# A change to a kernel

A Trainium2 kernel in raw Bass. Each change is traced through the code before it is run; then its result is given, and at the end why.

## The inputs

From the reference program:

~~~python
D_MODEL = 1024
BATCH = 1
SEQ = 256
DEPTH = 4
GRID_W = 64
CTX_LEN = 256
N_MIXERS = 3
N_A = (DEPTH + 2) // 3
N_B = (DEPTH + 1) // 3
N_C = DEPTH // 3
SSM_EXPAND = 2
SSM_D_INNER = SSM_EXPAND * D_MODEL
SSM_HEAD_DIM = 64
SSM_HEADS = SSM_D_INNER // SSM_HEAD_DIM
SSM_STATE = 128
SSM_GROUPS = 8
SSM_CONV = 5
SSM_CHUNK = 128
SSM_BC_DIM = SSM_GROUPS * SSM_STATE
SSM_CONV_DIM = SSM_D_INNER + 2 * SSM_BC_DIM
SSM_IN_DIM = SSM_D_INNER + SSM_CONV_DIM + 2 * SSM_HEADS
ATTN_HEADS = 16
ATTN_KV_HEADS = 4
ATTN_HEAD_DIM = 64
ATTN_WIDTH = ATTN_HEADS * ATTN_HEAD_DIM
ATTN_KV_WIDTH = ATTN_KV_HEADS * ATTN_HEAD_DIM
ATTN_IN_DIM = ATTN_WIDTH + 2 * ATTN_KV_WIDTH + ATTN_WIDTH
ATTN_Q_BLOCK = 128
ROPE_THETA = 10000.0
POOL_WIDTH = 2 * D_MODEL
POOL_WINDOWS = (2, 4, 8, 16)
POOL_GROUPS = len(POOL_WINDOWS)
POOL_GROUP_DIM = POOL_WIDTH // POOL_GROUPS
DEEPNORM_ALPHA = (2 * DEPTH) ** 0.25
DEEPNORM_BETA = (8 * DEPTH) ** -0.25
LN_EPS = 1e-5
RMS_EPS = 1e-6
F32 = jnp.float32
~~~

The reference program's inputs, by name, type and shape:

~~~text
x: float32 [1, 256, 1024]
c: float32 [1, 1024]
ctx: float32 [1, 256, 1024]
c_ctx: float32 [1024]
mod_w: float32 [4, 1024, 3072]
mod_b: float32 [4, 3072]
ln_g: float32 [4, 1024]
ln_b: float32 [4, 1024]
ssm_w_in: float32 [2, 1024, 6208]
ssm_conv_w: float32 [2, 5, 4096]
ssm_conv_b: float32 [2, 4096]
ssm_dt_bias: float32 [2, 2, 32]
ssm_a_log: float32 [2, 2, 32]
ssm_d: float32 [2, 32]
ssm_norm_g: float32 [2, 2048]
ssm_w_out: float32 [2, 2048, 1024]
attn_w_in: float32 [1, 1024, 2560]
attn_q_norm: float32 [1, 64]
attn_k_norm: float32 [1, 64]
attn_w_out: float32 [1, 1024, 1024]
pool_w_in: float32 [1, 1024, 4096]
pool_group_w: float32 [1, 4, 512, 512]
pool_scale: float32 [1, 2048]
pool_w_out: float32 [1, 2048, 1024]
~~~

## The kernel

This version passes the check below. Parts that the changes do not touch are left out, as marked.

~~~python
import math
def backbone(nc, ins, out, depth=4):
    import concourse.bass as bass
    from concourse import mybir
    from contextlib import ExitStack
    F32, F32R = mybir.dt.float32, mybir.dt.float32r
    ACT, ALU = mybir.ActivationFunctionType, mybir.AluOpType
    ds = bass.ds
    D = ins["x"].shape[2]
    KT = D // 128
    NT = 4
    TOK = NT * 128
    SEG = TOK // 2
    DI = ins["ssm_norm_g"].shape[1]
    HEADS = ins["ssm_d"].shape[1]
    GRP = 8
    HG = HEADS // GRP
    PH = DI // HEADS
    GW = HG * PH
# ... lines 20 to 26 left out
    AW, KVW = NH * HD, NKV * HD
    PW = ins["pool_w_out"].shape[1]
    PGW = PW // 4
# ... lines 30 to 33 left out
    def sb(name, shape, dt=F32, at=ctx):
        return at.enter_context(nc.sbuf_tensor(name, shape, dt))
    def sem(name):
        return ctx.enter_context(nc.semaphore(name))
# ... lines 38 to 42 left out
    w_lo = sb("w_lo", [128, WS, UNIT], F32R)
# ... lines 44 to 49 stand in the diff
    ident = sb("ident", [128, 128])
    upto = sb("upto", [128, 128])
# ... lines 52 to 58 stand in the diff
    mam = ExitStack()
    cum_b = sb("cum_b", [128, NT, 2, HG, 128], at=mam)
# ... lines 61 to 64 left out
    mam = ExitStack()
    xc = sb("xc", [128, 4, TOK], at=mam)
    ys = sb("ys", [128, 16, TOK], at=mam)
    mam.close()
    yh4 = sb("yh4", [128, 4, TOK], F32R)
    ylo = sb("ylo", [128, 16, TOK], F32R)
    mam = ExitStack()
# ... lines 72 to 89 stand in the diff
    vv = sb("vv", [128, NT, KVW], at=mam)
# ... lines 91 to 100 left out
    mam = ExitStack()
# ... lines 102 to 110 left out
    mam = ExitStack()
    rows = sb("rows", [128, 5, 128], at=mam)
    mam.close()
    hf1 = sb("hf1", [128, KT, 128])
    ps = ctx.enter_context(nc.psum_tensor("ps", [128, 8, 512], F32))
# ... lines 116 to 122 stand in the diff
    head_full = [sem(f"head_full{q}") for q in range(4)]
    c_loaded, hf_d = sem("c_loaded"), sem("hf_d")
    par_loaded, par_turned, par_done = sem("par_loaded"), sem("par_turned"), sem("par_done")
    const_done, in_loaded, out_stored = sem("const_done"), sem("in_loaded"), sem("out_stored")
    tail_d = sem("tail_d")
# ... lines 128 to 134 left out
        def wait(self, engine, back=0):
            engine.wait_ge(self.sem, self.n - back)
    def last_layer(L):
        return L == DEEP - 1
    def out_tiles(L):
        return [2, 3] if last_layer(L) else [0, 1, 2, 3]
# ... lines 141 to 156 left out
        if key in W_PLACED:
# ... lines 158 to 168 left out
    HEAD_SUMS, HEAD_UNITS = 2, 16
    def mods_until(L, n=None):
        return sum(len(MOD_SUMS[l]) for l in range(L)) + (len(MOD_SUMS[L]) if n is None else n)
# ... lines 172 to 174 left out
    def step_sum(L, i):
        todo = [(0, 2), (0, 3)] + [(1, n) for n in range(len(MOD_SUMS[1]))] if L == 0 and depth > 1 else []
        return todo[i - 1] if 1 <= i <= len(todo) else None
# ... lines 178 to 185 left out
    for L in range(depth):
# ... lines 187 to 238 left out
    def load_item(key, slot):
        dst = raw[:, slot, :]
        L, what, i, a = key
        j = L // 3
        d = dst.rearrange("p (k n) -> p k n", n=256)
        half = slice(4 * a, 4 * a + 4)
# ... lines 245 to 249 left out
        if L % 3 == 0:
# ... lines 251 to 257 left out
            c0 = (DI if what == "x" else 0) + GW * i
        elif L % 3 == 1:
            w = ins["attn_w_in"][j]
            c0 = {"q": 256 * i, "k": AW, "v": AW + KVW, "g": AW + 2 * KVW + 256 * i}[what]
        else:
# ... lines 263 to 267 left out
            c0 = (0 if what == "u" else PW) + PGW * g + 256 * t
        return [(d, w_in_view(w, c0, 256, 4 * a, 4 * a + 4))]
# ... lines 270 to 285 stand in the diff
        if L % 3 == 0:
            names = " ".join((SSD_PE, SSD_ACT, SSD_DVE, SSD_POOL)).split()
            s["cum_loaded"] = cum_loaded
            s["cum_stored"] = sem(f"cum_stored{L}")
            s["dtpar_loaded"] = sem(f"dtpar_loaded{L}")
# ... lines 291 to 301 left out
        s["base"]["resid_d"] = 2 * sum(len(out_tiles(l + 1)) for l in range(L))
# ... lines 303 to 309 left out
        L, what, i, a = key
# ... lines 311 to 313 left out
                return (s["out_p"], i + 1) if i + 1 < chunks(L) else (s["acc_p"], len(out_tiles(L)) + last_layer(L))
# ... lines 315 to 329 left out
        if key in IS_EARLY:
            c = early_chunk(key)
            return [ylo[:, c + 2 * a:c + 2 * a + 2, :].rearrange("p c n -> p (c n)") for a in range(2)]
        if key in IS_LATE:
# ... lines 334 to 339 left out
    def w_place_free(eng, key):
        if key in IS_EARLY:
            s = lay[key[0] - 1]
            if key[0] == 2 and IS_EARLY[key] < 2:
                eng.wait_ge(s["sc_p"], 2 * 6 * NKV)
# ... lines 345 to 351 stand in the diff
        r = R_OF[key]
# ... lines 353 to 355 left out
        act.activation(hi, w_shaped(key, raw[:, r % RS, :], width), ACT.Copy).then_inc(hi_done, 1)
# ... lines 357 to 361 left out
        if key not in IS_LATE:
# ... lines 363 to 390 left out
    def project(pe, o, key, t, done, t0=0, t1=TOK):
# ... lines 392 to 400 left out
        L, _, part, k = unit
# ... lines 402 to 415 left out
    def pe_mod_units(pe, L, n, units, b, col=0):
        for u in units:
            pe_mod_unit(pe, u, b, col, u[3] == MOD_SUMS[L][n][1], u[3] == MOD_SUMS[L][n][2] - 1)
    def head_place(u):
        flat = lambda t: t.rearrange("p c n -> p (c n)")
        if u < 8:
            return flat(ys[:, 2 * u:2 * u + 2, :])
        return (flat(xc[:, 0:2, :]), flat(xc[:, 2:4, :]), flat(y[:, :, :]),
                xw[:, 0:2, :, :].rearrange("p k d n -> p (k d n)"),
# ... lines 425 to 435 stand in the diff
            so_far = mine
        else:
            so_far = par[:, 0, 24 * L + KT * part:24 * L + KT * part + KT].unsqueeze(2).broadcast_to((128, KT, 2))
        dve.wait_ge(mod_turned, mods_until(L, n + 1))
        dve.tensor_tensor(mine, mod_t[:, :, 0:2], so_far, ALU.add).then_inc(mod_done, 1)
# ... lines 441 to 450 left out
    def y_done(L, g, name):
        ops = y_ops(L)
        return len(ops) * g + ops.index(name) + 1
# ... lines 454 to 471 left out
        j, kind = (0, n) if n < 4 else divmod(n + 2, 6)
# ... lines 473 to 476 left out
    def c_of(g):
        return xcc[:, :] if g % 2 else xc[:, 3, :]
    GATE_STEP = 4
    def ssd_project(pe, L, i, k):
        s = lay[L]
        t0 = SEG if last_layer(L) and k >= 3 else 0
        what = ("x", "bc", "z")[k // 2]
        proj_bank_free(pe, L, i, k)
        if i == 0 and k < 2:
            t0 = SEG
        project(pe, proj_bank(i, k), (L, what, i if k < 4 else i - 1), k % 2, s[what + "_p"], t0)
    def pe_turn_inputs(pe, L, g):
        s = lay[L]
        for t in range(3):
            pe.wait_ge(s["silu_a"], 4 * g + t + 1)
            if g:
# ... lines 493 to 500 stand in the diff
        for c in range(2 if last_layer(L) else 0, NT):
# ... lines 502 to 542 stand in the diff
    def n_chunks(L):
# ... lines 544 to 552 left out
    def pe_scan_lat(pe, L, g, mods=None):
        s = lay[L]
        pe.wait_ge(s["h_d"], 5 * g + 5)
# ... lines 556 to 569 stand in the diff
        mods = step_sum(L, i)
        units = units_of(*mods) if mods else []
        has_ssd = 1 <= i <= GRP
        if i < GRP:
            ssd_project(pe, L, i, 0)
            if i == 0:
                pe_dt_turn(pe, L)
# ... lines 577 to 584 stand in the diff
            if has_ssd:
# ... lines 586 to 605 left out
            return
# ... lines 607 to 613 stand in the diff
        if last_layer(L):
# ... lines 615 to 621 stand in the diff
            pe.wait_ge(s["h_d"], 5 * g + 1)
# ... lines 623 to 626 left out
            pe_mod_units(pe, *mods, units[2:], 6)
# ... lines 628 to 634 stand in the diff
        pe.wait_ge(s["g0_d"], 2 * GRP)
        for tt in out_tiles(L):
# ... lines 637 to 639 left out
    def ssd_act_step(act, L, i):
        s = lay[L]
        g = i - 1
        t0 = SEG if last_layer(L) else 0
        has_in, has_ssd = i < GRP, 1 <= i <= GRP
        first, nc = first_chunk(L), n_chunks(L)
        def first_tap(k):
            if k == 3:
                if i >= 2:
# ... lines 649 to 656 stand in the diff
            act.activation(dst[:, a:], proj_bank(i, k)[:, a:], ACT.Identity, scale=gp[:, i, 6 * k + 2:6 * k + 3],
                           bias=gp[:, i, 6 * k + 5:6 * k + 6]).then_inc(s["tap_a"], 1)
# ... lines 659 to 667 stand in the diff
                act.wait_ge(s["t1_p"], 4 * g + t + 1)
# ... lines 669 to 675 stand in the diff
                act.activation(dst, bank[4 + t].rearrange("p (c n) -> p c n", n=128),
                               ACT.Copy).then_inc(s["turned_a"], 1)
        def cb_dt(n):
# ... lines 679 to 682 left out
            for h in range(HG):
                last = act.activation(Wb[:, n % 2, h, :], cb[:, 1, c, :], ACT.Copy,
                                      scale=sg[:, g, 48 + 4 * c + h:49 + 4 * c + h])
# ... lines 686 to 691 left out
        def squares(o):
            for t in range(2):
                act.wait_ge(s["g0_d"], 2 * o + t + 1)
                if 2 * o + t:
# ... lines 696 to 701 stand in the diff
            for c in range(4):
                act_yhi(act, L, c)
            cb_dt(0)
# ... lines 705 to 716 left out
            for c in (8, 9):
# ... lines 718 to 723 stand in the diff
            cb_dt(1)
            z_silu(g, 1)
            exps((0, 1))
            for c in range(4):
                act_yhi(act, L, c)
# ... lines 729 to 762 left out
        if has_ssd:
# ... lines 764 to 769 stand in the diff
# ... lines 770 to 788 left out
    def ssd_dve_step(dve, L, i, T):
        s = lay[L]
        g = i - 1
        t0 = SEG if last_layer(L) else 0
        has_in, has_ssd = i < GRP, 1 <= i <= GRP
        mods = step_sum(L, i)
        first, nc = first_chunk(L), n_chunks(L)
        def by_head(ap, shape):
            return ap.unsqueeze(len(shape) - 1).broadcast_to(shape)
# ... lines 798 to 814 left out
        def decay(n):
            offset(n)
# ... lines 817 to 823 stand in the diff
            c = first + n
            T["seg_d"].wait(dve)
            T["seg_d"].inc(dve.tensor_tensor(cum_b[:, c, 0, :, :], cum_b[:, c, 0, :, :], cum_b[:, c, 1, :, :], ALU.min))
# ... lines 827 to 846 left out
        def state(k):
            if k == 0:
                dve.wait_ge(s["st_p"], 3 * g + 1)
                if g:
                    dve.wait_ge(s["scan_p"], scan_done(L, g - 1, "it3"))
                T["h_d"].inc(dve.tensor_copy(Hs[:, 0, :, :], bank[6].rearrange("p (d n) -> p d n", d=2)))
                return
# ... lines 854 to 860 stand in the diff
                Hs[:, k - 1, :, :].rearrange("p d (h q) -> p (d h) q", q=PH),
                by_head(e, (128, 8, PH)), ALU.mult))
        def state_added(k):
            dve.wait_ge(s["st_p"], 3 * g + k + 1)
# ... lines 865 to 867 left out
        def y_op(n, name, out_, a, b, op):
            job = {"a1": "in01", "a2": "it01", "a3": "it01", "b1": "in23", "m": "it3", "c2": "it3", "c3": "it3"}[name]
            dve.wait_ge(s["scan_p"], scan_done(L, n, job))
# ... lines 871 to 914 stand in the diff
# ... lines 915 to 928 left out
# ... lines 929 to 935 stand in the diff
                dve_split(dve, L, "out", c, 0)
# ... lines 937 to 948 stand in the diff
# ... lines 949 to 963 left out
# ... lines 964 to 970 stand in the diff
# ... lines 971 to 983 left out
# ... lines 984 to 998 stand in the diff
# ... lines 999 to 1045 left out
    def ssd_pool_cum(pool, L, g, cs):
        s = lay[L]
# ... lines 1048 to 1057 stand in the diff
        first, nc = first_chunk(L), n_chunks(L)
        if not g:
# ... lines 1060 to 1062 left out
            pool.wait_ge(s["dt_d"], DT_D.index("sg") + 1)
            pool.memset(sqs[:, 1, :], 0.0).then_inc(s["sq_g"], 1)
# ... lines 1065 to 1076 stand in the diff
            pool.wait_ge(s["cbm_d"], 2 * g + 1)
            if nc * g + n >= 2:
                pool.wait_ge(s["w_d"], nc * g + n - 1)
# ... lines 1080 to 1096 stand in the diff
            pool_squares(pool, L, g - 1)
        if g + 1 < GRP:
# ... lines 1099 to 1101 left out
    def pool_squares(pool, L, o):
        s = lay[L]
        t0 = SEG if last_layer(L) else 0
# ... lines 1105 to 1107 left out
            pool.tensor_tensor(sqs[:, 1, t0:], sqs[:, 1, t0:], sqs[:, 0, t0:], ALU.add).then_inc(s["sq_g"], 1)
    hd = lambda d: slice(HEADS * d, HEADS * d + HEADS)
    t256 = lambda buf, k: buf[:, :, :, :].rearrange("p a h n -> p (a h n)")[:, 256 * k:256 * k + 256]
    def ssd_pe_dt(pe, L, t0, t1):
        s = lay[L]
        hi, lo = pe_unit(pe, L, "dt", 0, 0)
        for k in range(KT):
            c = slice(64 * k, 64 * k + 64)
            last = three_pass(pe, bank[3][0:64, t0:t1], hi[:, c], lo[:, c], h_hi[:, k, t0:t1], h_lo[:, k, t0:t1],
                              k == 0, k == KT - 1)
# ... lines 1118 to 1124 stand in the diff
        for tt in range(NT):
            last = pe.transpose(bank[5][:, 64 * tt:64 * tt + 64], dt_rows()[:, 128 * tt:128 * tt + 128],
                                ident[0:64, 0:64])
        last.then_inc(s["dt_p"], 1)
    def ssd_pe_cum(pe, L):
        s = lay[L]
        pe.wait_ge(s["dt_d"], DT_D.index("dtA") + 1)
        dtA = t256(Wb, 2)
# ... lines 1133 to 1141 left out
    def cum_of(d):
        return bank[7][:, 256 * d:256 * d + 256].rearrange("p (c n) -> p c n", c=NT)[:, :, HEADS * d:HEADS * d + HEADS]
    def heads_of(buf, d):
        return buf.rearrange("p (c n) -> p c n", c=NT)[:, :, HEADS * d:HEADS * d + HEADS]
    DT_D = ["gp", "v", "nabs", "w", "r", "zero", "num", "den", "inv", "numu", "pos", "log1p", "dt", "dtA",
            "cum", "tailarg", "tail", "sg"]
    def ssd_act_start(act, L):
        s = lay[L]
# ... lines 1150 to 1156 stand in the diff
        act.wait_ge(s["dt_d"], DT_D.index("w") + 1)
        act.activation(t256(Wb, 0), t256(Wa, 2), ACT.Ln).then_inc(s["dt_a"], 1)
        act_split2(act, L, "x", 1)
# ... lines 1160 to 1174 stand in the diff
            assert todo.pop(0) == name
            instruction.then_inc(s["dt_d"], 1)
        def need(name):
            dve.wait_ge(s["dt_d"], DT_D.index(name) + 1)
        return op, need
    def ssd_dve_start(dve, L):
# ... lines 1181 to 1184 left out
        lnw, r, dtA, dt = (t256(Wb, k) for k in range(4))
        b4 = lambda ap: ap.unsqueeze(1).broadcast_to((128, NT, 2 * HEADS))
        q4 = lambda ap: ap.rearrange("p (c n) -> p c n", c=NT)
# ... lines 1188 to 1197 left out
        if L:
# ... lines 1199 to 1205 stand in the diff
        op("w", dve.tensor_scalar(w, e, 1.0, None, ALU.add))
# ... lines 1207 to 1220 left out
        op("log1p", dve.tensor_tensor(lnw, lnw, r, ALU.mult))
        need("log1p")
# ... lines 1223 to 1229 stand in the diff
        op, need = dt_steps(dve, s, DT_D.index("cum"))
        v, zero, lnw, dt = t256(Wa, 0), t256(Wa, 3), t256(Wb, 0), t256(Wb, 3)
        dve.wait_ge(s["cum_p"], 1)
        dve.tensor_copy(heads_of(zero, 0), cum_of(0))
        op("cum", dve.tensor_copy(heads_of(zero, 1), cum_of(1)))
        need("cum")
        op("tailarg", dve.tensor_tensor(v, bank[5][:, 0:256], zero, ALU.subtract))
    def ssd_dve_tail(dve, L):
        s = lay[L]
        op, need = dt_steps(dve, s, DT_D.index("tail"))
        v, lnw, dt = t256(Wa, 0), t256(Wb, 0), t256(Wb, 3)
        dve.wait_ge(s["dt_a"], 6)
        op("tail", dve.tensor_tensor(lnw, v, dt, ALU.mult))
# ... lines 1243 to 1268 stand in the diff
        j = L // 3
        if L == 0:
            pool.wait_ge(par_done, 6)
# ... lines 1272 to 1280 stand in the diff
        first = chunks(L) - 4
        if c >= first:
            return yh4[:, c - first, :]
        return h_hi[:, c, :] if c < KT else h_lo[:, c - KT, :]
    def act_yhi(act, L, c):
        s = lay[L]
        t0 = SEG if last_layer(L) else 0
        kind = L % 3
# ... lines 1289 to 1301 left out
        t0 = SEG if last_layer(L) else 0
# ... lines 1303 to 1312 left out
    def out_chunk(pe, L, n, c, halves=(0, 1)):
        s = lay[L]
        tiles, nk = out_tiles(L), chunks(L)
# ... lines 1316 to 1321 left out
        for half in halves:
# ... lines 1323 to 1332 left out
    def stage_a(pe, L, n, cs=range(4)):
# ... lines 1334 to 1350 left out
    def pe_out(pe, L, c0=4):
# ... lines 1352 to 1388 left out
    def act_out(act, L, c0=0):
# ... lines 1390 to 1395 left out
    def dve_out(dve, L, c0=0):
# ... lines 1397 to 1402 left out
    GATE_BANK = (7, 5, 7)
    def pe_gate(pe, L):
        s = lay[L]
        pe.wait_ge(mod_done, mods_until(L))
        pe.transpose(bank[GATE_BANK[L % 3]][0:2 * KT, 0:128], mod_col[:, L % 2, 2 * KT:3 * KT, :].rearrange("p k s -> p (k s)"),
                     ident[:, :]).then_inc(s["gate_p"], 1)
# ... lines 1409 to 1419 stand in the diff
        for st in (1,) if last_layer(L) else (0, 1):
            src = gate_dram[L].rearrange("(k s) n -> s k n", s=2)[st].partition_broadcast(128)
            pool.dma_start(gate_b[:, st, :].rearrange("p (k n) -> p k n", n=128), src).then_inc(s["gate_loaded"], 16)
# ... lines 1423 to 1448 left out
        for half in range(2):
# ... lines 1450 to 1453 left out
    def act_affine(act, s, n, tt, base, halves=(0, 1)):
        st = tt // 2
        for half in halves:
# ... lines 1457 to 1507 left out
        dve.wait_ge(mod_done, mods_until(L, next(n for n, x in enumerate(MOD_SUMS[L]) if x[0] == 2)))
# ... lines 1509 to 1529 left out
        tiles = out_tiles(L)
# ... lines 1531 to 1609 left out
        tiles = out_tiles(L)
# ... lines 1611 to 1729 left out
        def fill(g, slot):
            if g < 2:
                if slot < 4:
                    if slot % 2 == 0:
                        pe.wait_ge(*((s["kq_a"], 12) if g == 0 else (s["gs_d"], 2 * g + 1 + slot // 2)))
                    tok_tile(pe, (6, 7), (L, "q", g + 2), slot, s["q_p"])
            if g < 3 and slot in GATE_SLOTS[g]:
                r = GATE_SLOTS[g].index(slot)
                if r % 2 == 0:
                    if g < 2:
                        pe.wait_ge(s["kq_a"], 4 * (g + 3) + 2 + r)
                    else:
                        pe.wait_ge(s["gs_d"], 2 * g + 1 + r // 2)
                gate_quarter(pe, L, g + 1, (6, 7), r)
            if g < 3 and slot in TURN_SLOTS[g]:
                r = TURN_SLOTS[g].index(slot)
                if r == 1 and more:
                    pe.wait_ge(mod_turned, mods_until(L + 1, g + 1))
                turn(g + 1, r)
            if g == 3:
                if slot >= 5 and slot % 2:
                    if slot == 5:
                        pe.wait_ge(s["gs_d"], 8)
                    out_chunk(pe, L, 3, (slot - 5) // 2)
            if more:
                if mod_slot(g, slot) is not None:
                    pe.wait_ge(s["turned_a"], 3 * g + (4 if g < 3 else 3))
                    q = mod_slot(g, slot)
                    n = mod_sum_at(g, slot)
                    if n == 4:
                        pe.wait_ge(mod_turned, mods_until(L + 1, 4))
                    pe_mod_units(pe, L + 1, n, layer_units(L + 1)[2 * q:2 * q + 2], 5)
# ... lines 1762 to 1821 left out
        def turned(g, r):
            act.wait_ge(s["turn_p_"], 3 * g + r + 1)
            if g >= 2:
                act.wait_ge(s["sc_p"], 2 * NPAIR * (g - 1))
            act.activation(k_of(g) if r == 0 else q_of(g)[r - 1], bank[5], ACT.Copy).then_inc(s["turned_a"], 1)
# ... lines 1827 to 2220 left out
        for r, (kind, n, key) in enumerate(items):
# ... lines 2222 to 2249 left out
        for L in range(depth):
# ... lines 2251 to 2277 left out
        for n, (dst, src) in enumerate(rowload):
# ... lines 2279 to 2298 left out
        for L in range(depth):
# ... lines 2300 to 2323 left out
        for L in range(depth):
# ... lines 2325 to 2362 left out
        for L in range(depth):
# ... lines 2364 to 2410 left out
~~~

## The check

Each version is built for the chip and then run in the instruction-level simulator with its race detector on. The run must end, and the outputs must be finite and agree with the reference within bounds. A version can fail by a data race, a semaphore race, a deadlock, NaN or inf, wrong values, a read of memory that it has not written, or a refusal by the build. The simulator fills memory that was never written with NaN and refuses most reads of bytes that still belong to an earlier tile.

## Change 1, to the kernel above

~~~diff
--- before.py
+++ after.py
@@ -44,6 +44,7 @@
     hf = sb("hf", [128, KT, 128])
     sqs = hf[:, :, :].rearrange("p (a k) n -> p a (k n)", a=2)
     mod_t = sb("mod_t", [128, KT, 32])
+    gate_rows = mod_t[0:2 * KT, 0:4, :].rearrange("p a n -> p (a n)")
     mod_col = sb("mod_col", [128, 2, 3 * KT, 2])
     ab = sb("ab", [128, 2, 2, KT])
     par = sb("par", [128, 5, 128])
@@ -52,7 +53,6 @@
     since = sb("since", [128, 128])
     ones = sb("ones", [128, 128])
     c_col = sb("c_col", [128, KT, 32])
-    gate_rows = sb("gate_rows", [2 * KT, 128])
     small = sb("small", [128, 64])
     stats = sb("stats", [128, NT, 2, 6])
     mv = sb("mv", [128, NT, 2])
@@ -72,18 +72,18 @@
     xT = sb("xT", [128, NT, GW], at=mam)
     BT = sb("BT", [128, NT, 128], at=mam)
     cb = sb("cb", [128, 2, NT, 128], at=mam)
-    xw = sb("xw", [128, 3, 2, GW], at=mam)
+    xw = sb("xw", [128, 2, 2, GW], at=mam)
     xcc = sb("xcc", [128, TOK], at=mam)
     Wa = sb("Wa", [128, 2, HG, 128], at=mam)
     Wb = sb("Wb", [128, 2, HG, 128], at=mam)
     Hs = sb("Hs", [128, 3, 2, GW], at=mam)
-    y = sb("y", [128, NT, GW], at=mam)
+    y = sb("y", [128, 2, TOK], at=mam)
     gp = sb("gp", [128, GRP, 24], at=mam)
-    SGW = 132
+    SGW = 104
     sg = sb("sg", [128, GRP, SGW], at=mam)
-    dtb_b = sb("dtb_b", [128, 2 * HEADS], at=mam)
-    alog_b = sb("alog_b", [128, 2 * HEADS], at=mam)
-    dsk_b = sb("dsk_b", [128, HEADS], at=mam)
+    ec = sb("ec", [128, 2, 3, SEG], at=mam)
+    dtb_b, alog_b, dsk_b = ec[:, 0, 0, 0:64], ec[:, 0, 0, 64:128], ec[:, 0, 0, 128:128 + HEADS]
+    dskc = sb("dskc", [128, 2 * GRP], at=mam)
     mam.close()
     mam = ExitStack()
     kk = sb("kk", [128, NT, NKV, 2, HD], at=mam)
@@ -116,7 +116,8 @@
     bank = [ps[:, b, :] for b in range(8)]
     pair = [ps[:, 2 * n:2 * n + 2, :].rearrange("p b n -> p (b n)") for n in range(4)]
     gate_dram = nc.dram_tensor("gate_scratch", (DEEP, 2 * KT, 128), F32, kind="Internal").ap()
-    cum_dram = nc.dram_tensor("cum_scratch", (2 * HEADS, TOK), F32, kind="Internal").ap()
+    ec_dram = nc.dram_tensor("ec_scratch", (HEADS, 3, SEG), F32, kind="Internal").ap()
+    cum_dram = nc.dram_tensor("cum_scratch", (GRP, 2, HG, TOK), F32, kind="Internal").ap()
     raw_full = [sem(f"raw_full{q}") for q in range(RS)]
     hi_done, lo_done = sem("hi_done"), sem("lo_done")
     mod_summed, mod_turned, mod_done = sem("mod_summed"), sem("mod_turned"), sem("mod_done")
@@ -270,16 +271,17 @@
     LOADS = []
     for r, (kind, n, key) in enumerate(items):
         LOADS.append((LOADS[r - RS] if r >= RS else 0) + 16 * len(load_item(key, 0)))
-    SSD_PE = ("dt_p cum_p x_p bc_p z_p t1_p st_p scan_p yt_p ss_p out_p acc_p")
-    SSD_ACT = ("dt_a turned_a tap_a silu_a exp_a cbdt_a sq_a yhi_a z_a")
+    SSD_PE = ("dt_p cum_p x_p bc_p z_p t1_p st_p scan_p ss_p out_p acc_p")
+    SSD_ACT = ("dt_a turned_a tap_a silu_a exp_a cbdt_a sq_a yhi_a z_a dx_a")
     SSD_DVE = ("dt_d cbm_d tap_d seg_d w_d m_d h_d y_d g0_d ylo_d")
-    SSD_POOL = ("xw_g dx_g wa_g sq_g")
+    SSD_POOL = ("xw_g wa_g sq_g")
     NORM_COUNTS = {"gate_p": 1, "gate_a": 1, "gate_stored": 16, "gate_loaded": 32, "ln_loaded": 32, "u_d": 5, "xhat_d": 1, "rms_d": 1, "rms_g": 1,
                    "ab_d": 4, "stat_g": 1, "turn_p": 2, "hf_a": 2, "hhi_a": 1, "hlo_d": 1, "resid_d": 2}
     PER_TILE = ("u_d", "xhat_d", "stat_g", "turn_p", "hf_a", "hhi_a", "hlo_d", "resid_d")
     HEAD_COUNTS = {"turn_p": 8, "hf_a": 4, "hhi_a": 4, "hlo_d": 4, "ab_d": 2}
     norm_sems = {n: sem(n) for n in NORM_COUNTS}
     cum_loaded = [sem(f"cum_loaded{c}") for c in range(NT)]
+    ec_stored, ec_loaded = sem("ec_stored"), sem("ec_loaded")
     lay = []
     for L in range(depth):
         s = {}
@@ -345,7 +347,7 @@
             else:
                 eng.wait_ge(s["out_p"], early_chunk(key) + 4)
         elif key in IS_LATE:
-            eng.wait_ge(lay[key[0]]["x_p"], 3)
+            eng.wait_ge(lay[key[0]]["t1_p"], 4 * GRP)
         elif RING_OF[key] >= WS:
             eng.wait_ge(*used(ring[RING_OF[key] - WS]))
     def act_split(act, *key, width=UNIT):
@@ -425,11 +427,17 @@
                 cb[:, :, :, :].rearrange("p a c n -> p (a c n)"), Wa[:, :, :, :].rearrange("p a h n -> p (a h n)"),
                 Wb[:, :, :, :].rearrange("p a h n -> p (a h n)"),
                 Hs[:, 0:2, :, :].rearrange("p k d n -> p (k d n)"))[u - 8]
+    def gates_before(L, n):
+        if L == 1:
+            return int(step_sum(0, GATE_STEP)[1] <= n)
+        return max(0, L - 1) + int(L > 1)
     def dve_mod_col(dve, L, n, b, col=0):
         part, k0, k1 = MOD_SUMS[L][n]
         dve.wait_ge(mod_summed, mod_units_until(L, n + 1))
         if mods_until(L, n):
             dve.wait_ge(mod_done, mods_until(L, n))
+        if gates_before(L, n):
+            dve.wait_ge(lay[0]["gate_stored"], 16 * gates_before(L, n))
         dve.transpose(mod_t[:, :, :].rearrange("p a n -> p (a n)"), bank[b][:, col:col + 256]).then_inc(mod_turned, 1)
         mine = mod_col[:, L % 2, KT * part:KT * part + KT, :]
         if k0:
@@ -493,8 +501,9 @@
                 pe.wait_ge(s["y_d"], y_done(L, g - 1, ("a3" if not last_layer(L) else "b1", "b1", "c3")[t]))
             if g and last_layer(L):
                 pe.wait_ge(s["h_d"], 5 * g)
+            src = ys[:, 2 * g + t, :] if t < 2 else xc[:, 2, :]
             for c in range(NT):
-                last = pe.transpose(bank[4 + t][:, 128 * c:128 * c + 128], xc[:, t, 128 * c:128 * c + 128],
+                last = pe.transpose(bank[4 + t][:, 128 * c:128 * c + 128], src[:, 128 * c:128 * c + 128],
                                     ident[:, :])
             last.then_inc(s["t1_p"], 1)
         pe.wait_ge(s["silu_a"], 4 * g + 4)
@@ -502,41 +511,31 @@
             k = slice(128 * c, 128 * c + 128)
             last = pe.matmul(bank[7][:, k], xc[:, 2, k], c_of(g)[:, k], start=True, stop=True)
         last.then_inc(s["t1_p"], 1)
-    def pe_turn_y(pe, L, g):
-        s = lay[L]
-        pe.wait_ge(s["y_d"], y_done(L, g, "c3"))
-        for t in range(2):
-            if g + 1 < GRP:
-                pe.wait_ge(s["turned_a"], 3 * (g + 1) + t + 1)
-            for c in out_tiles(L):
-                last = pe.transpose(bank[4 + t][:, 128 * c:128 * c + 128], y[:, c, 128 * t:128 * t + 128],
-                                    ident[:, :])
-            last.then_inc(s["yt_p"], 1)
     def pe_states(pe, L, g, k):
         s = lay[L]
         f, r = ((0, 1), (1, 0), (2, 3))[k]
-        if k == 0:
-            pe.wait_ge(s["turned_a"], 3 * g + 3)
-        elif g:
-            pe.wait_ge(s["g0_d"], 2 * (g - 1) + k)
         pe.wait_ge(s["turned_a"], 3 * g + 3)
         pe.wait_ge(s["xw_g"], 3 * g + k + 1)
         b = bank[(6, 4, 5)[k]]
-        pe.matmul(b[:, 0:GW], BT[:, f, :], xw[:, k, 0, :], start=True, stop=True)
-        pe.matmul(b[:, GW:2 * GW], BT[:, r, :], xw[:, k, 1, :], start=True, stop=True).then_inc(s["st_p"], 1)
+        pe.matmul(b[:, 0:GW], BT[:, f, :], xw[:, k % 2, 0, :], start=True, stop=True)
+        pe.matmul(b[:, GW:2 * GW], BT[:, r, :], xw[:, k % 2, 1, :], start=True, stop=True).then_inc(s["st_p"], 1)
     def pe_intra(pe, L, g, c0, b):
         s = lay[L]
         for c in (c0, c0 + 1):
             pe.wait_ge(s["m_d"], n_chunks(L) * g + c - first_chunk(L) + 1)
             for h in range(HG):
-                o = bank[b][:, GW * (c - c0) + PH * h:GW * (c - c0) + PH * h + PH]
-                last = pe.matmul(o, cum_b[:, c, 0, h, :], xT[:, c, PH * h:PH * h + PH], start=True, stop=True)
+                t, e = divmod(h, 2)
+                q = SEG * t + 128 * (c - c0)
+                last = pe.matmul(bank[b][PH * e:PH * e + PH, q:q + 128], xT[:, c, PH * h:PH * h + PH],
+                                 cum_b[:, c, 0, h, :], start=True, stop=True)
         last.then_inc(s["scan_p"], 1)
     def pe_inter(pe, L, g, b, *states):
         s = lay[L]
         for a, (c, k, d) in enumerate(states):
-            last = pe.matmul(bank[b][:, GW * a:GW * a + GW], c_of(g)[:, 128 * c:128 * c + 128],
-                             Hs[:, k, d, :], start=True, stop=True)
+            for t in range(2):
+                q = SEG * t + 128 * a
+                last = pe.matmul(bank[b][:, q:q + 128], Hs[:, k, d, 128 * t:128 * t + 128],
+                                 c_of(g)[:, 128 * c:128 * c + 128], start=True, stop=True)
         last.then_inc(s["scan_p"], 1)
     def first_chunk(L):
         return 2 if last_layer(L) else 0
@@ -556,14 +555,14 @@
         pe_intra(pe, L, g, 2, 5)
         if mods:
             pe.wait_ge(mod_turned, mods_until(mods[0], mods[1] + 1))
-        pe_inter(pe, L, g, 6, (2, 1, 0), (2, 2, 1))
+        pe_inter(pe, L, g, 6, (2, 1, 0), (3, 2, 0))
         if last_layer(L):
             pe.wait_ge(s["cbm_d"], 2 * g + 2)
             if g + 1 == GATE_STEP:
                 pe.wait_ge(s["gate_a"], s["base"]["gate_a"] + 1)
         else:
             pe.wait_ge(s["y_d"], y_done(L, g, "a1"))
-        pe_inter(pe, L, g, 7, (3, 2, 0), (3, 1, 1))
+        pe_inter(pe, L, g, 7, (2, 2, 1), (3, 1, 1))
     def ssd_pe_step(pe, L, i):
         s = lay[L]
         g = i - 1
@@ -577,8 +576,6 @@
             if has_ssd:
                 pe_turn_inputs(pe, L, g)
             ssd_project(pe, L, i, 1)
-            if i >= 2:
-                pe_turn_y(pe, L, i - 2)
             ssd_project(pe, L, i, 2)
             if i == 0:
                 ssd_pe_cum(pe, L)
@@ -607,7 +604,6 @@
         ssd_project(pe, L, GRP, 4)
         pe_turn_inputs(pe, L, g)
         ssd_project(pe, L, GRP, 5)
-        pe_turn_y(pe, L, g - 1)
         pe_states(pe, L, g, 0)
         pe_states(pe, L, g, 1)
         pe_states(pe, L, g, 2)
@@ -615,7 +611,6 @@
             stage_pair(pe, L, 0)
             pe_scan_lat(pe, L, g)
             stage_pair(pe, L, 2)
-            pe_turn_y(pe, L, g)
             stage_pair(pe, L, 4)
             return
         if mods:
@@ -628,7 +623,6 @@
         stage_a(pe, L, 1, (0, 1))
         pe_scan_lat(pe, L, g, mods)
         stage_a(pe, L, 1, (2, 3))
-        pe_turn_y(pe, L, g)
     def pe_sum_squares(pe, L):
         s = lay[L]
         pe.wait_ge(s["sq_g"], 2 * GRP + 1)
@@ -649,8 +643,8 @@
                     act.wait_ge(s["scan_p"], scan_done(L, i - 2, "it3"))
                 dst, a = c_of(i), t0
             else:
-                if g >= 0:
-                    act.wait_ge(s["t1_p"], 4 * g + (4 if k == 2 else k + 1))
+                if g >= 0 and k == 2:
+                    act.wait_ge(s["t1_p"], 4 * g + 4)
                 dst, a = xc[:, k, :], 0
             what = "x" if k < 2 else "bc"
             act.wait_ge(s[what + "_p"], 3 * i + 1 + 2 * (k % 2))
@@ -659,9 +653,21 @@
         def silu(k):
             act.wait_ge(s["tap_d"], 16 * i + 4 * k + 4)
             d = c_of(i)[:, t0:] if k == 3 else xc[:, k, :]
-            act.activation(d, d, ACT.Silu).then_inc(s["silu_a"], 1)
+            if L == 0 and i == 0 and k == 0:
+                act.wait_ge(mod_summed, HEAD_UNITS)
+            act.activation(ys[:, 2 * i + k, :] if k < 2 else d, d, ACT.Silu).then_inc(s["silu_a"], 1)
+        def dx():
+            if g:
+                act.wait_ge(s["g0_d"], 2 * g)
+            else:
+                act.wait_ge(s["dt_d"], DT_D.index("sg") + 1)
+                act.wait_ge(s["cum_stored"], 32)
+            for t in range(2):
+                act.activation(y[:, t, t0:], ys[:, 2 * g + t, t0:], ACT.Copy,
+                               scale=dskc[:, 2 * g + t:2 * g + t + 1]).then_inc(s["dx_a"], 1)
         def z_silu(n, t):
             act.wait_ge(s["z_p"], 3 * n + 1 + 2 * t)
+            act.wait_ge(s["dx_a"], 2 * n + t + 1)
             act.activation(ys[:, 2 * n + t, t0:], proj_bank(n + 1, 4 + t)[:, t0:], ACT.Silu).then_inc(s["z_a"], 1)
         def turned():
             for t in range(3):
@@ -669,7 +675,6 @@
                 if g and t < 2:
                     act.wait_ge(s["scan_p"], scan_done(L, g - 1, "in23"))
                     act.wait_ge(s["xw_g"], 3 * g)
-                    act.wait_ge(s["dx_g"], g)
                 if g and t == 2:
                     act.wait_ge(s["st_p"], 3 * g)
                 dst = xT[:, :, 128 * t:128 * t + 128] if t < 2 else BT[:, :, :]
@@ -696,6 +701,7 @@
                     act.wait_ge(s["sq_g"], 2 * o + t + 1)
                 act.activation(sqs[:, 0, t0:], ys[:, 2 * o + t, t0:], ACT.Square).then_inc(s["sq_a"], 1)
         if not has_in and last_layer(L):
+            dx()
             z_silu(g, 0)
             turned()
             z_silu(g, 1)
@@ -718,6 +724,7 @@
                 act_split(act, L, "out", c, 0)
             return
         if not has_in:
+            dx()
             z_silu(g, 0)
             turned()
             cb_dt(0)
@@ -764,6 +771,7 @@
             act_split2(act, L, "z", g)
         silu(1)
         first_tap(2)
+        dx()
         if i >= 2:
             squares(i - 2)
         if i == GATE_STEP:
@@ -817,7 +825,7 @@
             least(n)
         def offset(n):
             c = first + n
-            dve.wait_ge(s["cum_loaded"][c], 32 * (GRP * (L // 3) + g) + 32)
+            dve.wait_ge(s["cum_loaded"][c], 16 * (GRP * (L // 3) + g) + 16)
             e = cum_b[:, c, :, :, :].rearrange("p d h n -> p (d h) n")
             T["seg_d"].inc(dve.tensor_tensor(e, e, by_head(sg[:, g, 8 * c:8 * c + 8], (128, 8, 128)), ALU.subtract))
         def least(n):
@@ -854,7 +862,7 @@
             state_decayed(k)
             state_added(k)
         def state_decayed(k):
-            e = sg[:, g, 112 + 8 * (k - 1):120 + 8 * (k - 1)]
+            e = sg[:, g, 88 + 8 * (k - 1):96 + 8 * (k - 1)]
             T["h_d"].wait(dve)
             T["h_d"].inc(dve.tensor_tensor(
                 Hs[:, k, :, :].rearrange("p d (h q) -> p (d h) q", q=PH),
@@ -871,44 +879,47 @@
             if name not in ("a1", "b1", "a2", "m"):
                 T["y_d"].wait(dve)
             T["y_d"].inc(dve.tensor_tensor(out_, a, b, op))
-        flat = lambda c: y[:, c:c + 2, :].rearrange("p c n -> p (c n)")
-        heads = lambda p: p.rearrange("p (e q) -> p e q", q=PH)
+        tiles = lambda p: p.rearrange("p (t n) -> p t n", t=2)
+        y_first, y_second = y[:, :, 0:SEG], y[:, :, SEG:TOK]
         def y_ctx_intra(n):
-            dve.wait_ge(s["dx_g"], n + 1)
-            y_op(n, "a1", flat(0), flat(0), bank[7], ALU.add)
+            dve.wait_ge(s["dx_a"], 2 * n + 2)
+            y_op(n, "a1", y_first, y_first, tiles(bank[7]), ALU.add)
         def y_ctx_scaled(n):
-            y_op(n, "a2", heads(bank[4]), heads(bank[4]), by_head(sg[:, n, 64:72], (128, 8, PH)), ALU.mult)
+            dve.wait_ge(ec_loaded, 32 * (GRP * (L // 3) + n) + 32)
+            y_op(n, "a2", tiles(bank[4]), tiles(bank[4]), ec[:, :, 0, :], ALU.mult)
         def y_ctx_inter(n):
-            y_op(n, "a3", flat(0), flat(0), bank[4], ALU.add)
+            y_op(n, "a3", y_first, y_first, tiles(bank[4]), ALU.add)
         def y_ctx(n):
             y_ctx_intra(n)
             y_ctx_scaled(n)
             y_ctx_inter(n)
         def y_lat_intra(n):
-            dve.wait_ge(s["dx_g"], n + 1)
-            y_op(n, "b1", flat(2), flat(2), bank[5], ALU.add)
+            dve.wait_ge(s["dx_a"], 2 * n + 2)
+            y_op(n, "b1", y_second, y_second, tiles(bank[5]), ALU.add)
         def y_lat_scaled(n):
-            y_op(n, "m", heads(pair[3]), heads(pair[3]), by_head(sg[:, n, 72:88], (128, 16, PH)), ALU.mult)
+            dve.wait_ge(ec_loaded, 32 * (GRP * (L // 3) + n) + 32)
+            sums = pair[3].rearrange("p (a t n) -> p a t n", a=2, t=2)
+            y_op(n, "m", sums, sums, ec[:, :, 1:3, :].rearrange("p t a n -> p a t n"), ALU.mult)
         def y_lat_inter(n, d):
-            half = pair[3].rearrange("p (c d n) -> p c d n", c=2, d=2)
-            y_op(n, ("c2", "c3")[d], y[:, 2:4, :], y[:, 2:4, :], half[:, :, d, :], ALU.add)
+            y_op(n, ("c2", "c3")[d], y_second, y_second, tiles(bank[6 + d]), ALU.add)
         def y_lat(n):
             y_lat_intra(n)
             y_lat_scaled(n)
             for d in range(2):
                 y_lat_inter(n, d)
-        def gate(o):
-            for t in range(2):
-                dve.wait_ge(s["yt_p"], 2 * o + t + 1)
-                dve.wait_ge(s["z_a"], 2 * o + t + 1)
-                dve.tensor_tensor(ys[:, 2 * o + t, t0:], bank[4 + t][:, t0:], ys[:, 2 * o + t, t0:],
-                                  ALU.mult).then_inc(s["g0_d"], 1)
+        def gate(o, t):
+            if t == 0:
+                dve.wait_ge(s["y_d"], y_done(L, o, "c3"))
+            dve.wait_ge(s["z_a"], 2 * o + t + 1)
+            dve.tensor_tensor(ys[:, 2 * o + t, t0:], y[:, t, t0:], ys[:, 2 * o + t, t0:],
+                              ALU.mult).then_inc(s["g0_d"], 1)
         if not has_in and last_layer(L):
             y_lat(i - 2)
+            gate(i - 2, 0)
+            gate(i - 2, 1)
             decay(0)
             decay(1)
             masks()
-            gate(i - 2)
             for c in (0, 1):
                 dve_ylo(dve, L, c)
             for c in (0, 1):
@@ -929,7 +940,8 @@
             for c in (4, 5):
                 dve_split(dve, L, "out", c, 0)
             y_lat(g)
-            gate(g)
+            gate(g, 0)
+            gate(g, 1)
             for c in range(6, 12):
                 dve_ylo(dve, L, c)
             for c in (6, 7):
@@ -937,12 +949,13 @@
             return
         if not has_in:
             y_lat(i - 2)
+            gate(i - 2, 0)
+            gate(i - 2, 1)
             decay(0)
             decay(1)
             masks()
             for c in (0, 1):
                 dve_split(dve, L, "out", c, 0)
-            gate(i - 2)
             weigh_steps(0)
             weigh_steps(1)
             state(0)
@@ -964,7 +977,8 @@
             weigh_steps(3)
             mix(3)
             y_lat(g)
-            gate(g)
+            gate(g, 0)
+            gate(g, 1)
             return
         if i == 0:
             taps(0)
@@ -984,15 +998,18 @@
         dve_split(dve, L, "bc", i, 1)
         if i >= 2:
             y_lat_inter(i - 2, 1)
-        decay(0)
+        offset(0)
+        if i >= 2:
+            gate(i - 2, 0)
+        least(0)
+        if i >= 2:
+            gate(i - 2, 1)
         tap(0, 0)
         mask(0)
         tap(0, 1)
         mask(1)
         tap(0, 2)
         tap(0, 3)
-        if i >= 2:
-            gate(i - 2)
         tap(1, 0)
         weigh_steps(0)
         tap(1, 1)
@@ -1048,10 +1065,20 @@
         for c in cs:
             if g:
                 pool.wait_ge(s["scan_p"], scan_done(L, g - 1, "in01" if c < 2 else "in23"))
-            for d in range(2):
-                r0 = HEADS * d + HG * g
-                src = cum_dram[r0:r0 + HG, 128 * c:128 * c + 128].partition_broadcast(128)
-                pool.dma_start(cum_b[:, c, d, :, :], src).then_inc(s["cum_loaded"][c], 16)
+            src = cum_dram[g].rearrange("d h n -> (d h) n")[:, 128 * c:128 * c + 128]
+            pool.dma_start(cum_b[:, c, :, :, :].rearrange("p d h n -> p (d h) n"),
+                           src.partition_broadcast(128)).then_inc(s["cum_loaded"][c], 16)
+    def ssd_pool_ec(pool, L, g):
+        s = lay[L]
+        a = 1 if last_layer(L) else 0
+        if g:
+            pool.wait_ge(s["y_d"], y_done(L, g - 1, "m"))
+        else:
+            pool.wait_ge(ec_stored, 64 * (L // 3) + 64)
+        for e in range(2):
+            src = ec_dram.rearrange("(g t e) a n -> g e t (a n)", t=2, e=2)[g][e][:, SEG * a:]
+            pool.dma_start(ec[PH * e:PH * e + PH, :, a:, :].rearrange("p t a n -> p t (a n)"),
+                           src.partition_broadcast(PH)).then_inc(ec_loaded, 16)
     def ssd_pool_step(pool, L, g):
         s = lay[L]
         t0 = SEG if last_layer(L) else 0
@@ -1065,12 +1092,14 @@
         spread = lambda ap, n: ap.unsqueeze(2).broadcast_to((128, HG, n))
         def weighted(k):
             cs = ((0, 1), (1, 0), (2, 3))[k]
-            if g:
-                pool.wait_ge(s["st_p"], 3 * (g - 1) + k + 1)
+            if k == 2:
+                pool.wait_ge(s["st_p"], 3 * g + 1)
+            elif g:
+                pool.wait_ge(s["st_p"], 3 * (g - 1) + (3, 2)[k])
             for d in range(2):
-                last = pool.tensor_tensor(xw[:, k, d, :].rearrange("p (h q) -> p h q", q=PH),
+                last = pool.tensor_tensor(xw[:, k % 2, d, :].rearrange("p (h q) -> p h q", q=PH),
                                           xT[:, cs[d], :].rearrange("p (h q) -> p h q", q=PH),
-                                          spread(sg[:, g, 88 + 8 * k + 4 * d:92 + 8 * k + 4 * d], PH), ALU.mult)
+                                          spread(sg[:, g, 64 + 8 * k + 4 * d:68 + 8 * k + 4 * d], PH), ALU.mult)
             last.then_inc(s["xw_g"], 1)
         def forward_part(n):
             c = first + n
@@ -1080,17 +1109,12 @@
             pool.tensor_tensor(Wa[:, n % 2, :, :], cb[:, 0, c, :].unsqueeze(1).broadcast_to((128, HG, 128)),
                                spread(sg[:, g, 32 + 4 * c:36 + 4 * c], 128), ALU.mult).then_inc(s["wa_g"], 1)
         pool.wait_ge(s["turned_a"], 3 * g + 2)
-        for k in range(3):
-            weighted(k)
+        weighted(0)
+        weighted(1)
         forward_part(0)
         forward_part(1)
-        if g:
-            pool.wait_ge(s["yt_p"], 2 * g)
-        for c in range(first, NT):
-            last = pool.tensor_tensor(y[:, c, :].rearrange("p (h q) -> p h q", q=PH),
-                                      xT[:, c, :].rearrange("p (h q) -> p h q", q=PH),
-                                      spread(sg[:, g, 128:132], PH), ALU.mult)
-        last.then_inc(s["dx_g"], 1)
+        ssd_pool_ec(pool, L, g)
+        weighted(2)
         for n in range(2, nc):
             forward_part(n)
         if g:
@@ -1118,7 +1142,7 @@
         if t1 == TOK:
             last.then_inc(s["dt_p"], 1)
     def dt_rows():
-        return y[0:64, 2:4, :].rearrange("p a n -> p (a n)")
+        return y[0:64, 1, :]
     def pe_dt_turn(pe, L):
         s = lay[L]
         pe.wait_ge(s["dt_a"], 1)
@@ -1150,7 +1174,7 @@
         act.wait_ge(s["dt_p"], 1)
         act.activation(dt_rows(), bank[3][0:64, :], ACT.Copy).then_inc(s["dt_a"], 1)
         act.wait_ge(s["dtpar_loaded"], 48)
-        act.activation(alog_b[:, :], alog_b[:, :], ACT.Exp).then_inc(s["dt_a"], 1)
+        act.activation(alog_b, alog_b, ACT.Exp).then_inc(s["dt_a"], 1)
         act_split2(act, L, "bc", 0)
         act.wait_ge(s["dt_d"], DT_D.index("nabs") + 1)
         act.activation(t256(Wa, 1), t256(Wa, 1), ACT.Exp).then_inc(s["dt_a"], 1)
@@ -1160,15 +1184,21 @@
     def ssd_act_cum(act, L):
         s = lay[L]
         act.wait_ge(s["cum_p"], 1)
-        ct = y[0:2 * HEADS, 0:2, :].rearrange("p a n -> p (a n)")
+        ct = y[0:2 * HEADS, 0, :]
         act.activation(ct, bank[4][0:2 * HEADS, :], ACT.Copy).then_inc(s["dt_a"], 1)
         act.wait_ge(s["dt_a"], 5)
-        act.dma_start(cum_dram, ct).then_inc(s["cum_stored"], 16)
+        for d in range(2):
+            act.dma_start(cum_dram[:, d, :, :], ct[hd(d), :]).then_inc(s["cum_stored"], 16)
         act.wait_ge(s["dt_d"], DT_D.index("tailarg") + 1)
         act.activation(t256(Wa, 0), t256(Wa, 0), ACT.Exp).then_inc(s["dt_a"], 1)
+        act.activation(t256(Wa, 2), bank[5][:, 0:256], ACT.Exp).then_inc(s["dt_a"], 1)
+        et = ec[0:2 * HEADS, 1, 0:2, :].rearrange("p a n -> p (a n)")
+        act.activation(et, bank[4][0:2 * HEADS, :], ACT.Exp).then_inc(s["dt_a"], 1)
+        act.wait_ge(s["dt_a"], 8)
+        act.dma_start(ec_dram[:, 0, 0:128], et[hd(1), 0:128]).then_inc(ec_stored, 16)
+        act.dma_start(ec_dram[:, 0, 128:256], et[hd(0), 128:256]).then_inc(ec_stored, 16)
         for d in range(2):
-            act.activation(heads_of(t256(Wa, 1), d), cum_of(d), ACT.Exp).then_inc(s["dt_a"], 1)
-        act.activation(t256(Wa, 2), bank[5][:, 0:256], ACT.Exp).then_inc(s["dt_a"], 1)
+            act.dma_start(ec_dram[:, 1 + d, :], et[hd(d), SEG:TOK]).then_inc(ec_stored, 16)
     def dt_steps(dve, s, first):
         todo = DT_D[first:]
         def op(name, instruction):
@@ -1199,7 +1229,10 @@
             dve_resid(dve, L - 1, (2, 3))
         dve.wait_ge(s["dt_p"], 2)
         dve.wait_ge(s["dtpar_loaded"], 48)
-        op("v", dve.tensor_tensor(q4(v), q4(bank[5][:, 0:256]), b4(dtb_b[:, :]), ALU.add))
+        for odd in range(2):
+            h = slice(PH * odd, PH * odd + PH)
+            dve.tensor_copy(dskc[h, :].unsqueeze(2), dsk_b[h, :].rearrange("p (n e) -> p n e", e=2)[:, :, odd:odd + 1])
+        op("v", dve.tensor_tensor(q4(v), q4(bank[5][:, 0:256]), b4(dtb_b), ALU.add))
         need("v")
         op("nabs", dve.scalar_tensor_tensor(e, v, -1.0, v, ALU.mult, ALU.min))
         dve.wait_ge(s["dt_a"], 3)
@@ -1223,7 +1256,7 @@
         op("dt", dve.tensor_tensor(dt, v, lnw, ALU.add))
         need("dt")
         dve.wait_ge(s["dt_a"], 4)
-        op("dtA", dve.scalar_tensor_tensor(q4(dtA), q4(dt), -1.0, b4(alog_b[:, :]), ALU.mult, ALU.mult))
+        op("dtA", dve.scalar_tensor_tensor(q4(dtA), q4(dt), -1.0, b4(alog_b), ALU.mult, ALU.mult))
         dve_split2(dve, L, "x", 1)
     def ssd_dve_cum(dve, L):
         s = lay[L]
@@ -1243,26 +1276,23 @@
     def ssd_dve_fill(dve, L):
         s = lay[L]
         op, need = dt_steps(dve, s, DT_D.index("sg"))
-        ecum, etot, cum = (t256(Wa, k) for k in (1, 2, 3))
+        etot, cum = t256(Wa, 2), t256(Wa, 3)
         tail, dt = t256(Wb, 0), t256(Wb, 3)
         need("tail")
-        dve.wait_ge(s["dt_a"], 9)
+        dve.wait_ge(s["dt_a"], 7)
         def fill(o, src, k0, n=1, step=1):
             q = src[:, :].rearrange("p (k g h) -> p g k h", g=GRP, h=HG)[:, :, k0:k0 + step * (n - 1) + 1:step, :]
             return dve.tensor_copy(sg[:, :, o:o + HG * n].rearrange("p g (k h) -> p g k h", h=HG), q)
         fill(0, cum, 0, 8)
         for d in range(2):
             fill(32 + 16 * d, dt, d, 4, 2)
-        fill(64, ecum, 1, 2)
-        fill(72, ecum, 4, 4)
-        fill(88, tail, 0, 2, 3)
-        fill(96, tail, 2)
-        fill(100, tail, 1)
-        fill(104, tail, 4, 2, 3)
-        fill(112, etot, 2)
-        fill(116, etot, 1)
-        fill(120, etot, 4, 2, 3)
-        op("sg", dve.tensor_copy(sg[:, :, 128:132], dsk_b[:, :].rearrange("p (g h) -> p g h", h=HG)))
+        fill(64, tail, 0, 2, 3)
+        fill(72, tail, 2)
+        fill(76, tail, 1)
+        fill(80, tail, 4, 2, 3)
+        fill(88, etot, 2)
+        fill(92, etot, 1)
+        op("sg", fill(96, etot, 4, 2, 3))
         need("sg")
     def ssd_pool_start(pool, L):
         s = lay[L]
@@ -1272,9 +1302,9 @@
         else:
             region_free(pool, L)
         for t, src in ((dtb_b, ins["ssm_dt_bias"][j]), (alog_b, ins["ssm_a_log"][j])):
-            pool.dma_start(t[:, :], src.rearrange("d h -> (d h)").partition_broadcast(128)).then_inc(s["dtpar_loaded"], 16)
-        pool.dma_start(dsk_b[:, :], ins["ssm_d"][j].partition_broadcast(128)).then_inc(s["dtpar_loaded"], 16)
-        pool.wait_ge(s["cum_stored"], 16)
+            pool.dma_start(t, src.rearrange("d h -> (d h)").partition_broadcast(128)).then_inc(s["dtpar_loaded"], 16)
+        pool.dma_start(dsk_b, ins["ssm_d"][j].partition_broadcast(128)).then_inc(s["dtpar_loaded"], 16)
+        pool.wait_ge(s["cum_stored"], 32)
     def region_free(eng, L):
         eng.wait_ge(lay[L - 1]["hlo_d"], lay[L - 1]["base"]["hlo_d"] + NT)
     def yhi_of(L, c):
@@ -1409,11 +1439,13 @@
     def act_gate(act, L):
         s = lay[L]
         act.wait_ge(s["gate_p"], s["base"]["gate_p"] + 1)
-        if L:
-            act.wait_ge(s["gate_stored"], s["base"]["gate_stored"])
-        act.activation(gate_rows[:, :], bank[GATE_BANK[L % 3]][0:2 * KT, 0:128], ACT.Copy).then_inc(s["gate_a"], 1)
+        if L % 3:
+            act.wait_ge(mod_done, mods_until(L))
+        else:
+            act.wait_ge(mod_done, mods_until(1, step_sum(0, GATE_STEP)[1]) if L == 0 else mods_until(L))
+        act.activation(gate_rows, bank[GATE_BANK[L % 3]][0:2 * KT, 0:128], ACT.Copy).then_inc(s["gate_a"], 1)
         act.wait_ge(s["gate_a"], s["base"]["gate_a"] + 1)
-        act.dma_start(gate_dram[L], gate_rows[:, :]).then_inc(s["gate_stored"], 16)
+        act.dma_start(gate_dram[L], gate_rows).then_inc(s["gate_stored"], 16)
     def pool_gate_load(pool, L):
         s = lay[L]
         pool.wait_ge(s["gate_stored"], s["base"]["gate_stored"] + 16)
~~~

### Trace

1. The diff, in order.
- `gate_rows` becomes a view of `mod_t[0:16, 0:4, :]`.
- `xw` goes from 3 slots to 2; `y` becomes `[128, 2, TOK]`; `SGW` 132 to 104; `ec` and `dskc` are new; `dtb_b`, `alog_b`, `dsk_b` become views of `ec`.
- `ec_dram`, `ec_stored`, `ec_loaded` are new; `cum_dram` is reshaped; `yt_p` and `dx_g` go, `dx_a` comes.
- The `IS_LATE` wait becomes `t1_p` 32; `gates_before` adds a wait on `gate_stored`.
- PE: x transposes read `ys[:, 2g+t]`; `pe_turn_y` is removed; intra and inter matmuls now write channel-major.
- ACT: `silu` for k<2 writes `ys`; `dx` is new; `z_silu` waits `dx_a`; a `t1_p` wait in `first_tap` for k<2 and a `dx_g` wait in `turned` go.
- DVE: y ops use `tiles(...)` and `ec`; `gate(o, t)` reads `y`; `sg` offsets move.
- Pool: one cum load per chunk, `ssd_pool_ec`, `weighted(2)` moved; its D·x product is removed.
- The dt start, cum stores, `ec` stores and `act_gate` change.

2. `gate_rows`. Could a `mod_t` transpose overwrite it before its DMA reads it? At L=0, `step_sum(0, 4)` is `todo[3]` = (1, 1). `act_gate` waits for `mods_until(1, 1)`, so the (1, 0) sum has finished with `mod_t`. The (1, 1) transpose waits for `gate_stored` 16, since `gates_before(1, 1)` = 1. At L=2 the count is 2, at L=3 it is 3. Closed for the printed lines; where layer 1 issues its gate is left out.

3. Shapes. `y` is 2·512 = 1024 columns against 4·256 before, and `xw[:, 0:2]` is 1024, so `head_place` still fits. `sg` has 8 fills of 4 (0–31), then 32–63, then tails to 87, then 88–103: width 104 is exact, and `state_decayed` reads 88–95 and 96–103.

4. Channel-major matmuls. For h=3: t=1, e=1, the output is partitions 64–127, columns from 256 + 128(c−c0), with M=64, K=128, N=128. Does the `start=True` of one head destroy another? The Trainium skill's PSUM page says `first_mm` clears bits, not data, and every group here is one matmul. Closed. `pe_inter` gives column 256t + 128a, the layout `tiles` reads. Bank 6 holds direction 0 of chunks 2 and 3, bank 7 direction 1, matching `bank[6 + d]` and `ec[:, :, 1:3]`.

5. `ec`. Four stores give 64, and the loader waits `64 * (L // 3) + 64`. `et` is partitions 0–63 of `ec[:, 1, 0:2]`, apart from the parameter views in `ec[:, 0, 0]`. Are the parameters read before the load replaces them? `dskc`, `v` and `dtA` come before `tailarg`, which ACT awaits before the stores. Closed. `dskc[p, 2g+t]` takes head 4g+2t+e with e = p//64, which is the channel order. Loads: `32 * (GRP * (L // 3) + g) + 32` matches two DMAs a group.

6. `xw` with two slots. `weighted(2)` waits `st_p` 3g+1, the read of slot 0. In the next group k=0 waits 3(g−1)+3 and k=1 waits 3(g−1)+2. Both are the last readers of their slot.

7. `y` between groups. `dx` for g waits `g0_d` 2g, both gates of g−1. For g=0 it waits `sg` and `cum_stored` 32, the second covering the DMA out of `ct`. `a1` and `b1` wait `dx_a` 2n+2. `gate` waits its own `c3`. All ordered.
   Whether the ordinary ACT path reaches `dx()` at i=0, with g=−1, depends on left-out lines 729–762; no guess is made.

8. `ys` now holds two things in one place: `silu` puts x in `ys[:, 2g+t]`, PE transposes it, `dx` reads it, and then `z_silu` overwrites it. Before, z had those bytes to itself. So `z_silu` must come after three events: silu, the `dx` read, and the PE transpose. Its waits are
   `act.wait_ge(s["z_p"], 3 * n + 1 + 2 * t)` and `act.wait_ge(s["dx_a"], 2 * n + t + 1)`.
   The second covers `dx`. The transpose signals `t1_p`, which is not named. Does `z_p` imply it?

9. Ordinary step, i=4, g=3. PE issues `ssd_project(pe, L, i, 0)`, then `pe_turn_inputs(pe, L, g)`, then k=1, k=2, and the z projections later. In addition, ACT's `first_tap(2)` waits `t1_p` 4·3+4 = 16 before `dx`. The Trainium skill's TensorE page says matmuls start and complete in program order, so `z_p` also follows. Closed for these steps.

10. Last step, i=8, g=7. PE's printed order is
    `ssd_project(pe, L, GRP, 4)`, `pe_turn_inputs(pe, L, g)`, `ssd_project(pe, L, GRP, 5)`.
    Here the first z projection precedes the transposes. ACT's order is `dx()`, `z_silu(g, 0)`, `turned()`. `z_silu(7, 0)` waits `z_p` 22, which is the increment of projection k=4 (groups 0–6 give 21), and `dx_a` 15. Neither follows the transposes of `ys[:, 14, :]`, which raise `t1_p` to 29.

11. Is there an indirect order? `dx` waits `g0_d` 14, the gates of group 6. These need `y_d` to `c3` of group 6 and `z_a` 13 and 14. The `c3` operands come from `scan_p` of group 6, issued by PE in step 7, before any transposition of group 7. PE's own waits in `pe_turn_inputs` on `y_d` point from DVE to PE, the wrong direction. ACT's last earlier `t1_p` wait is in `first_tap(2)` at i=7, for 4·6+4 = 28, one short of 29. `turned` does wait `t1_p` 29, but only after `z_silu(g, 0)`.
    So nothing orders PE's read of `ys[:, 14, :]` before ACT's write of the same bytes. For t=1, `z_silu(7, 1)` comes after `turned` and behind projection 5, so it is ordered.

12. The same sequence occurs in both final branches: the last-layer branch also runs `dx()`, `z_silu(g, 0)`, `turned()`. In layer 0, `t0` is 0, so the whole 512-column tile overlaps; in layer 3 it is columns 256–511. In time the transposes may often run first, which would leave values right, but the missing edge exists on every schedule.

13. Remaining places. `cum_loaded` drops to one DMA of 16 per group, and the wait is 16·(…)+16. `dt_a` counts: the cum copy is 5, then 6, 7, 8; DVE's tail waits 6 and fill 7. The `IS_LATE` destination is in left-out lines.

14. Forecast: the layouts and counts hold where printed. The fault met first is the unordered overwrite of `ys[:, 14, :]` by `z_silu(7, 0)` against PE's transposes at the last step of layer 0, which the race detector should report. The unseen i=0 path of `dx` is a lesser doubt.

Verdict before the run: it fails with a data race (chance of passing: 10 in 100).

### Result

The version failed with a data race.

~~~text
RaceCondition: Single-core race (core 0)
WRITE(ys) without proper synchronization with prior op READ(ys) which is PE instruction #1804, but this WRITE is only synchronized with PE instructions through #1803.
Prior Instruction I-10041 :  PE Matmult wait:S[y_d0]>=45 out=[dt.float32@ps_set+2048:[[4096, 128], [1, 128]]] in=[dt.float32@ident_set:[[128, 128], [1, 128]], dt.float32@ys_set+7168:[[8192, 128], [1, 128]]] start_tensor_calc=True stop_tensor_calc=True is_transpose=True tile_size=(128, 128) tile_position=(0, 0) 
Current Instruction I-2106 : ACT Activation wait:S[dx_a0]>=15 out=[dt.float32@ys_set+7168:[[8192, 128], [1, 512]]] in=[dt.float32@ps_set+1024:[[4096, 128], [1, 512]], 0, 1, 0] func=ActivationFunctionType.Silu  update:S[z_a0]++1
~~~

## Trying a fix

Steps 8 to 12 found this fault. ACT's I-2106, `z_silu(7, 0)` after `dx_a0` >= 15, writes `ys_set+7168`, tile 14, without being ordered after PE #1804, a transpose reading it. `z_silu` must wait for its tile's `t1_p`; placed there, one wait serves both final branches.

~~~diff
--- before.py
+++ after.py
@@ -669,4 +669,5 @@
             act.wait_ge(s["z_p"], 3 * n + 1 + 2 * t)
             act.wait_ge(s["dx_a"], 2 * n + t + 1)
+            act.wait_ge(s["t1_p"], 4 * n + t + 1)
             act.activation(ys[:, 2 * n + t, t0:], proj_bank(n + 1, 4 + t)[:, t0:], ACT.Silu).then_inc(s["z_a"], 1)
         def turned():
~~~

For group 7 the wait is `t1_p` 29, raised by the last transpose of `ys[:, 14, :]`, so the overwrite follows every read. Those transposes need only earlier silus and group 6's results, not `z_a` 15, and `turned()` waits for the same count next; no cycle appears. Ordinary steps already reached `t1_p` 4g+4 before `dx`. The remaining risk is a second fault in the last step or in layers 1 to 3, which this run never cleared. Chance of passing: 75 in 100.

The patched version passed the check.

The run confirms that the `t1_p` wait closes the race and adds no deadlock; the patched version was not run on a chip. It cures the fault and keeps the change. In the last step it adds only the order that was missing, `z_silu(g, 0)` after the transposes of its tile; elsewhere it is redundant.

"need only earlier silus and group 6's results" is too narrow: PE also issues projection 4 first, whose `proj_bank_free` lines are left out.

## Why change 1 failed

The rule comes from the message: a write must be synchronized with the earlier read of the same bytes. A matmul's increment covers PE's work up to it and what PE had already waited for, so a projection issued before the transposes says nothing about them.

Before the change the transposes read `xc`, so `z_silu` could not touch their source.

The race can matter on a chip: the Trainium skill's architecture page calls unsynced concurrent access to the same memory a real hazard. No run here shows wrong values.

The trace in hindsight. The forecast before the first run was right. Steps 10 and 11 decided it, and the message bears them out.

Step 8 has a false phrase: "z had those bytes to itself". `head_place` puts units in `ys[:, 2 * u:2 * u + 2, :]` for u < 8, and the old `gate` wrote its product there in place.

Step 9's "the z projections later" rests on left-out lines, though the `t1_p` 16 wait closes that step alone. Step 12's last-layer twin was not reported; the wait inside `z_silu` covers it too. Step 7's doubt about `dx()` at i = 0 is settled by the patched version passing with the `dx()` calls left in place.

To carry over. When a buffer is given a second use, check that the write of the second use is ordered after every reader of the first; between compute instructions, on one engine by a wait or an explicit drain, otherwise by waits, direct or through other engines. Check separately any step, such as the last one here, whose issue order differs from the ordinary step. An increment does not cover work that its engine issues later.
